# A change to a kernel

A Trainium2 kernel in raw Bass. Each change is traced through the code before it is run; then its result is given, and at the end why.

## The inputs

From the reference program:

~~~python
D_MODEL = 1024
BATCH = 1
SEQ = 256
DEPTH = 2
CONV_WIDTH = D_MODEL
CONV_K = 3
POOL_WIDTH = D_MODEL
POOL_GROUPS = 4
POOL_WINDOWS = (2, 4, 8, 16)
N_HEADS = 16
N_KV_HEADS = 4
HEAD_DIM = D_MODEL // N_HEADS
WINDOW = 128
BLOCK = 128
N_BUCKETS = 32
MAX_DISTANCE = 128
N_BRANCHES = 3
D_FF = -(-8 * D_MODEL // (3 * 256)) * 256
EPS = 1e-6
NEG_INF = -1e30
Q_WIDTH = N_HEADS * HEAD_DIM
KV_WIDTH = N_KV_HEADS * HEAD_DIM
IN_SIZES = (CONV_WIDTH, CONV_WIDTH, CONV_WIDTH, POOL_WIDTH, Q_WIDTH, KV_WIDTH, KV_WIDTH,
            D_MODEL, D_MODEL, D_MODEL)
IN_TOTAL = sum(IN_SIZES)
DEPTH_2 = 1
HG_HEADS = 4
HG_HD = 128
HG_WIDTH = HG_HEADS * HG_HD
HG_CHUNK = 64
NSA_HEADS = 8
NSA_KV_HEADS = 2
NSA_HD = 64
NSA_GROUP = NSA_HEADS // NSA_KV_HEADS
NSA_WIDTH = NSA_HEADS * NSA_HD
NSA_KV_WIDTH = NSA_KV_HEADS * NSA_HD
N_BRANCH = 3
CMP_BLOCK = 32
CMP_STRIDE = 16
CMP_HIDDEN = 256
SLC_BLOCK = 64
SLC_TOPK = 16
SLC_Q_CHUNK = 64
WIN = 512
WIN_Q_BLOCK = 128
ROPE_DIM = NSA_HD // 4
def setup_inputs(seed=0):
    out = dict(first_inputs(seed))
    for name, value in second_inputs(seed + 1).items():
        if name != "x":
            out[name + "_2"] = value
    return out
def setup_inputs(seed=0):
    import zlib
    import numpy as np
    out = dict(_drawn_inputs(seed))
    spreads = {}
    factors = {'pool_scale': 4.122,
     'attn_sink': 27.697,
     'g_ffn': 2.9,
     'g_final': 2.683,
     'norm1_g_2': 6.708,
     'hg_norm_g_2': 21.408,
     'q_norm_g_2': 91.269,
     'k_norm_g_2': 29.9,
     'pe_cmp_2': 200.0,
     'norm2_g_2': 19.899,
     'conv_b_2': 20.029}
    for name, (base, spread) in spreads.items():
        noise = np.random.default_rng([zlib.crc32(name.encode()), seed]).standard_normal(out[name].shape)
        drawn = base * np.exp(spread * noise) if base else spread * noise
        out[name] = __import__('jax').numpy.asarray(drawn.astype(out[name].dtype))
    for name, factor in factors.items():
        out[name] = (out[name] * factor).astype(out[name].dtype)
    return out
~~~

## The kernel

This version passes the check below. Parts that the changes do not touch are left out, as marked.

~~~python
from contextlib import ExitStack
import math
import numpy as np
import concourse.bass as bass
from concourse import mybir
F32 = mybir.dt.float32
F32R = mybir.dt.float32r
I32 = mybir.dt.int32
ALU = mybir.AluOpType
ACT = mybir.ActivationFunctionType
AX = mybir.AxisListType
P = 128
T = 256
NT = T // P
D = 1024
KT = D // P
L = 2
H1, KV1, HD = 16, 4, 64
# ... lines 19 to 28 left out
RING = 4
# ... lines 30 to 35 left out
NCMP = (T - 32) // 16 + 1
# ... lines 37 to 112 left out
def columns(widths):
# ... lines 114 to 118 left out
PARAMS, NPARAM = columns(
    [("layer", L * 48), ("b_ada", 48), ("norm1", 8), ("norm2", 8),
     ("lb", 2 * HG), ("g_cols", 4), ("pe", 32), ("w_cmp2k", 256), ("w_cmp2v", 128),
     ("conv_w2", 132), ("conv_b2", 44), ("w_ng", KT * 24)])
CONSTS, NCONST = columns(
    [("ident", P), ("causal", T), ("cmp_mask", NT * NCMP), ("any_valid", NT), ("inv_freq", 8), ("four", 2 * NCMP)])
NROWS = NHEADS * ROPE + P
def kernel_body(nc, x_in, stream, ada, params, consts, masks, positions, rel_bias,
                      onehot, inv_count, sink, bias_rows, rows_in, c_in, norm_rows, out):
    with ExitStack() as ctx:
        def sb(name, shape, dt=F32):
            return ctx.enter_context(nc.sbuf_tensor(name, shape, dt))
        def sem(name):
            return ctx.enter_context(nc.semaphore(name))
# ... lines 133 to 136 left out
        h = sb("h", [P, 2, KT, T], F32R)
        feed = sb("feed", [P, 2, KT, T], F32R)
        w_ng = sb("w_ng", [P, 2, KT * 24], F32R)
        sig = sb("sig", [P, 4, 2, T])
        xs = sig.rearrange("p a b t -> p (a b t)").rearrange("p (n d) -> p n d", n=NT)
# ... lines 142 to 145 left out
        var, dev, inv_dev, warm = (stats[:, 4 + 2 * i:6 + 2 * i] for i in range(4))
        var2, dev2, inv2 = (small[:, 4 + 2 * i:6 + 2 * i] for i in range(3))
        prm = sb("prm", [P, NPARAM])
        cst = sb("cst", [P, NCONST])
        spare = prm[:, PARAMS["w_ng"][0]:PARAMS["w_ng"][0] + PARAMS["w_ng"][1]]
        mod, mod_l = spare[:, 48:96], spare[:, 96:96 + ADA_L]
        gmod = spare[:, 120:136].rearrange("p (a b) -> p a b", a=2)
        sinks = sb("sinks", [P, L * H1])
        invc = sb("invc", [P, 4 * 16])
        rel_bias_sb = sb("rel_bias_sb", [33, H1])
# ... lines 156 to 181 left out
        merged = one(KT, T)
        bias_t = one(H1, 3 * P)
        qT = one(KT, T)
        kd = one(KV1, T)
        v1 = one(NT, T)
        S1 = one(2, 2, T)
# ... lines 188 to 197 left out
        onehot_sb = qT.rearrange("p a b -> p (a b)")[0:33, 0:512]
# ... lines 199 to 216 left out
        y = flat(hqq)[:, 0:NT * NHEADS * HD].rearrange("p (n h d) -> p n h d", n=NT, h=NHEADS)
        squares = flat(hEF)[:, 0:NT * (NQ + NK) * HD].rearrange("p (n h d) -> p n h d", n=NT, h=NQ + NK)
# ... lines 219 to 224 left out
        vcr = two(NT, 2, 2 * HD)
# ... lines 226 to 234 left out
        V4 = two(4, 2, HD)
# ... lines 236 to 249 left out
        junk = arena[:, 0:KT * T].rearrange("p (a t) -> p a t", a=4)
        moved = arena[:, D:D + 2 * T].rearrange("p (a t) -> p a t", a=2)
        junk2 = arena[:, 4 * KT * T:5 * KT * T].rearrange("p (a t) -> p a t", a=4)
        moved_tile = arena[:, 6144:6144 + NT * D].rearrange("p (n k t) -> p n k t", n=NT, k=KT)
        k_twice = PT.rearrange("p u h s -> p (u h s)").rearrange("p (n h a d) -> p n h a d", n=NT, h=KV1, a=2)
        beside = {"gate": feed.rearrange("p a k t -> p a (k t)"),
                  "v": v_beside[:, :, :], "nq": nq_beside[:, :, :]}
        final = stats[:, 12:16].rearrange("p (n a) -> p n a", n=NT)
        def split_of(x):
# ... lines 259 to 264 stand in the diff
            return bank[2 + kv][:, T:T + 4 * NCMP].rearrange("p (m a) -> p m a", m=2)
        def unit2(u):
            group, kind = divmod(u, 6)
            if kind < 2:
                return 0, kind, (2 * group, 2 * group + 1)
# ... lines 270 to 277 left out
        def prmc(name, a=0, n=None):
            at, w = PARAMS[name]
            return prm[:, at + a:at + (w if n is None else a + n)]
# ... lines 281 to 283 left out
        ident = cc("ident")
# ... lines 285 to 287 left out
        w_loaded = [sem(f"w_loaded{i}") for i in range(RING)]
        small_loaded = sem("small_loaded")
        tables_in = sem("tables_in")
        bias_loaded = sem("bias_loaded")
        x_loaded = [sem("x_loaded0"), sem("x_loaded1")]
# ... lines 293 to 298 stand in the diff
        bias_out = sem("bias_out")
        bias_in = sem("bias_in")
        c_loaded = sem("c_loaded")
        c_sig = sem("c_sig")
        row_loaded = sem("row_loaded")
# ... lines 304 to 308 left out
        xs_ready = sem("xs_ready")
        x_turned = sem("x_turned")
        std_ready = sem("std_ready")
        h_ready = sem("h_ready")
# ... lines 313 to 336 left out
        t_high = sem("t_high")
# ... lines 338 to 452 left out
        def _(sp):
            at_, w_ = CONSTS["ident"]
            n_ = L * 48
            assert PARAMS["layer"] == (0, n_) and at_ == 0
# ... lines 457 to 464 stand in the diff
            sp.dma_start(cst[:, w_:NCONST], consts[:, w_:NCONST]).then_inc(tables_in, 16)
            sp.dma_start(prm[:, n_:NPARAM], params[:, n_:NPARAM]).then_inc(tables_in, 16)
            for dst, src in ((sinks[:, :], sink.partition_broadcast(P)),
                             (invc[:, :], inv_count.partition_broadcast(P))):
                sp.dma_start(dst, src).then_inc(small_loaded, 16)
            sp.dma_start(ring[:, 3, :], stream[3]).then_inc(w_loaded[3], 16)
            looped = AT[L, "c1v", 1] // RING * RING
            with sp.Fori(1, looped // RING) as it:
                for s in range(RING):
                    src = stream[it * RING + s]
                    sp.wait_ge(wl_ready, it * (2 * RING) + 2 * (s + 1 - RING))
                    sp.dma_start(ring[:, s, :], src).then_inc(w_loaded[s], 16)
            for g in range(looped, NCHUNKS):
                sp.wait_ge(wl_ready, 2 * (g - RING + 1))
                if STREAM[g - RING] in UNSPLIT:
                    sp.wait_ge(cmp_used, UNSPLIT.index(STREAM[g - RING]) // 2 + 1)
                sp.dma_start(ring[:, g % RING, :], stream[g]).then_inc(w_loaded[g % RING], 16)
            for i, q in enumerate(QUARTERS["rows"]):
                sp.wait_ge(out_ready, i + 1)
                sp.dma_start(out[q[0] * P:(q[0] + 1) * P, q[1] * 2 * T:(q[1] + 1) * 2 * T], x_quarter(q)) \
                    .then_inc(out_done, 16)
            sp.wait_ge(out_done, 64)
        @block.gpsimd
        def _(pool):
            pool.wait_ge(bias_sb, 1)
            by_distance = S1.rearrange("p u h s -> p (u h s)")[0:H1, 0:SKEW]
            pool.dma_start(bias_dram.rearrange("(h q n) -> h q n", h=H1, q=SHIFTS)[:, :, 0:SKEW],
                           by_distance.unsqueeze(1).broadcast_to([H1, SHIFTS, SKEW])).then_inc(bias_out, 16)
            pool.wait_ge(bias_out, 16)
            for q0 in range(0, P, SHIFTS):
                pool.dma_start(bias_t[q0:q0 + SHIFTS], bass.AP(bias_dram.tensor, P - 1 - q0, [
                    [SKEW, SHIFTS], [SHIFTS * (SKEW + 1), H1], [1, 3 * P]])).then_inc(bias_in, 16)
# ... lines 497 to 501 left out
            for dst, src in ((rows_sb[:, :], rows_in.partition_broadcast(P)), (pair_mask[:, :, :], masks)):
                pool.dma_start(dst, src).then_inc(block2_loaded, 16)
# ... lines 504 to 506 left out
            for a in range(NADA):
                if a in row_at:
                    i = row_at[a]
                    pool.wait_ge(xs_ready, 4 * i + 4)
# ... lines 511 to 529 left out
        def _(pe):
            def chunk(x, w, part):
                return split_of(x)[:, part, :].rearrange("p (k n) -> p k n", n=w)
            def split_wait(x, half):
                pe.wait_ge(wl_ready, AT[x] * 2 + half + 1)
            def turn_tile(n, i, banks):
                for kt in range(KT):
                    if kt % 4 == 0:
                        pe.wait_ge(xs_ready, 4 * n + 2 * i + kt // 4 + 1)
                    mm = pe.transpose(bank[banks[kt // 4]][:, kt % 4 * P:(kt % 4 + 1) * P], xs[:, i, kt * P:(kt + 1) * P], ident)
                    if kt % 4 == 3:
# ... lines 541 to 552 stand in the diff
                pe.matmul(out_, a[0], b[0], start=first, stop=False)
                pe.matmul(out_, a[0], b[1], start=False, stop=False)
                return pe.matmul(out_, a[1], b[0], start=False, stop=last)
            def project(b, c, rhs, ready={}, at=0, kts=KT, parts=(0, 1)):
                w = [chunk(c, T, part) for part in range(2)]
                for m in parts:
                    for k in range(kts):
                        if m == 0 and k % 4 == 0:
                            split_wait(c, 1 if kts < KT else k // 4)
# ... lines 562 to 567 left out
            def project_rows(c, lhs, half, banks, ready={}, parts=(0, 1), ks=range(4)):
                k0 = 4 * half
                w = [chunk(c, 2 * T, part) for part in range(2)]
                for i in parts:
                    for k in ks:
# ... lines 573 to 576 left out
                        mm = product(bank[banks[i]], [lhs[:, part, k0 + k, i * P:(i + 1) * P] for part in range(2)],
                                     [w[part][:, k, :] for part in range(2)], k0 + k == 0, k0 + k == KT - 1)
                return mm
            def pairs_of(semaphore, base):
                return {2 * j: (semaphore, base + j + 1) for j in range(KT // 2)}
            def each_of(semaphore, base):
                return {k: (semaphore, base + k + 1) for k in range(KT)}
            def project_tokens(b, c, parts=(0, 1), kts=range(KT), ready={}):
                w = [chunk(c, T, part) for part in range(2)]
                for m in parts:
                    for k in kts:
# ... lines 588 to 591 left out
                        mm = product(bank[b][:, m * T:(m + 1) * T], [h[:, i, k, m * P:(m + 1) * P] for i in range(2)],
                                     [w[i][:, k, :] for i in range(2)], k == 0, k == KT - 1)
# ... lines 594 to 596 left out
            def down(c, j, parts=(0, 1), ks=range(2), halves_=range(2)):
                w = [chunk(c, D, part) for part in range(2)]
                for i in parts:
                    for k in ks:
                        if i == 0:
                            split_wait(c, k)
                        for n in halves_:
                            mm = product(bank[4 + 2 * i + n],
                                         [feed[:, part, 2 * (j % 2) + k, i * P:(i + 1) * P] for part in range(2)],
                                         [w[part][:, k, n * 2 * T:(n + 1) * 2 * T] for part in range(2)],
                                         j + k == 0, j == FJ - 1 and k == 1)
                return mm
            def two_token_jobs(names, bs, t, turned):
# ... lines 610 to 614 left out
                project_tokens(bs[1], (l, *second), (0,), range(4, KT))
                project_tokens(bs[0], (l, *first), (1,), ready=rows_in_).then_inc(job_done, 1)
                project_tokens(bs[1], (l, *second), (1,)).then_inc(job_done, 1)
            def turn_pairs(b, source):
                for m in range(2):
                    for i in range(NT):
                        mm = pe.transpose(bank[b][:, m * T + i * P:m * T + (i + 1) * P], source(m, i), ident)
                return mm
            pe.wait_ge(bias_loaded, 48)
            pe.matmul(bank[4][0:H1, :], rel_bias_sb[:, :], onehot_sb, start=True, stop=True).then_inc(bias_psum, 1)
            for l in range(L):
                def scores(i):
                    p, n = divmod(i, NT)
                    if i == 0:
                        pe.wait_ge(act_evac, l * len(ACT_JOBS) + act_count(("kd", 1)))
                    if i >= 1:
                        pe.wait_ge(s_read, l * UNITS1 + i)
                    for hh in range(2):
                        mm = pe.matmul(bank[4 + hh][:, 0:T],
                                       qT[hh * HD:(hh + 1) * HD, p, n * P:(n + 1) * P],
                                       kd[hh * HD:(hh + 1) * HD, p // 2, :], start=True, stop=True)
                    mm.then_inc(s_done, 1)
                def turn(i):
# ... lines 638 to 642 left out
                    for hh in range(2):
                        for s in range(2):
                            mm = pe.transpose(bank[6][:, (2 * hh + s) * P:(2 * hh + s + 1) * P],
                                              S1[:, i % 2, hh, s * P:(s + 1) * P], ident)
                    mm.then_inc(pt_done, 1)
                def values(p):
# ... lines 649 to 651 left out
                    for hh in range(2):
                        for s in range(2):
                            mm = pe.matmul(bank[7][hh * HD:(hh + 1) * HD, 0:T],
                                           v1[:, s, p // 2 * HD:(p // 2 + 1) * HD], PT[:, hh, s, :],
                                           start=(s == 0), stop=(s == 1))
                    mm.then_inc(pv_done, 1)
                for k, (name, j) in enumerate(LAYER_JOBS):
# ... lines 659 to 672 left out
                    elif name in ("v", "k"):
                        mm = project_tokens(b, c, ready={(0, k_): (h_ready, k_ + 1) for k_ in range(KT)} if name == "v" else {})
# ... lines 675 to 755 left out
            def rows(name, j, lhs, half, banks, ready={}, parts=(0, 1)):
# ... lines 757 to 767 left out
            def turn_q():
                pe.wait_ge(y_ready, 1)
                for i in range(NT):
                    for p in range(4):
                        mm = pe.transpose(bank[i][:, p * P:(p + 1) * P], y[:, i, 2 * p:2 * p + 2, :].rearrange("p h d -> p (h d)"), ident)
# ... lines 773 to 877 left out
            def hg_output():
                pe.wait_ge(level_read, HG_STEPS)
                pe.wait_ge(*release2(("hi", 1)))
                for hd in range(HG):
                    at = slice(hd * P, (hd + 1) * P)
# ... lines 883 to 886 left out
            def turn_hg():
                pe.wait_ge(ho_ready, 1)
                for hd in range(HG):
                    for i in range(NT):
                        mm = pe.transpose(bank[4 + hd // 2][:, hd % 2 * T + i * P:hd % 2 * T + (i + 1) * P],
                                          hF_rows[:, i, hd * P:(hd + 1) * P], ident)
# ... lines 893 to 902 left out
            rows("kk", 0, h, 0, (2, 3))
            rows("kk", 1, h, 1, (2, 3))
# ... lines 905 to 928 left out
            rows("hi", 0, h, 0, (4, 5), parts=(0,))
            scores2(1)
            rows("hi", 0, h, 0, (4, 5), parts=(1,))
            level(3)
            second_weights()
            rows("hi", 1, h, 1, (4, 5), parts=(0,))
            score_compressed()
            level(4)
            rows("hi", 1, h, 1, (4, 5), parts=(1,))
# ... lines 938 to 940 left out
            rows("hg", 0, h, 0, (4, 5), parts=(0,))
            turn2(1)
            rows("hg", 0, h, 0, (4, 5), parts=(1,))
# ... lines 944 to 947 left out
            rows("hg", 1, h, 1, (4, 5), parts=(0,))
            turn2(3)
            rows("hg", 1, h, 1, (4, 5), parts=(1,))
# ... lines 951 to 970 left out
            rows("out", 0, feed, 0, (4, 5), parts=(0,))
            turn2(10)
            rows("out", 0, feed, 0, (4, 5), parts=(1,))
            turn2(11)
            rows("out", 1, feed, 0, (6, 7), parts=(0,))
            values2(5)
            rows("out", 1, feed, 0, (6, 7), parts=(1,))
# ... lines 978 to 980 left out
            rows("out", 3, feed, 1, (6, 7))
            for k, (name, j) in enumerate(BLOCK2_JOBS):
# ... lines 983 to 989 left out
                first = each_of(h_ready, KT) if (name, j) == ("fa", 0) else {}
# ... lines 991 to 997 left out
        def _(act):
            for dst, src in ((rel_bias_sb[0:32, :], rel_bias), (rel_bias_sb[32:33, :], bias_rows), (onehot_sb, onehot)):
                act.dma_start(dst, src).then_inc(bias_loaded, 16)
            def split_high(x, halves_=(0, 1)):
# ... lines 1002 to 1007 left out
                for half in halves_:
                    n = slice(half * CHUNK // 2, (half + 1) * CHUNK // 2)
# ... lines 1010 to 1013 left out
            def square(k, order, i):
                q = QUARTERS[order][i]
                if k == 0:
                    act.wait_ge(x_loaded[q[0]], 16)
                act.wait_ge(x_ready, 4 * k + i + 1)
                act.activation(junk[:, i], x_quarter(q), ACT.Square, accum_out=sum_sq[:, q[0], q[1]:q[1] + 1]) \
                    .then_inc(sq_ready, 1)
            def deviation(k, i):
                act.wait_ge(var_ready, 2 * k + i + 1)
# ... lines 1023 to 1038 stand in the diff
                    act.copy(h[:, 0, 4 * a:4 * a + 4, i * P:(i + 1) * P], bank[banks[a]].rearrange("p (k t) -> p k t", k=4)) \
# ... lines 1040 to 1049 stand in the diff
                        act.activation(moved[:, kt % 2, :], src, ACT.Identity, bias=shift[:, kt:kt + 1],
                                       scale=g[:, kt:kt + 1]).then_inc(t_high, 1)
            def tile_moved(i, a, banks, g, shift):
                act.wait_ge(tile_turned, 4 * (2 * L - 1) + 2 * i + a + 1)
                for kt in range(4 * a, 4 * a + 4):
                    ins = act.activation(moved_tile[:, i, kt, :], bank[banks[a]][:, kt % 4 * P:(kt % 4 + 1) * P], ACT.Identity,
                                         bias=shift[:, kt:kt + 1], scale=g[:, kt:kt + 1])
                ins.then_inc(kt_moved, 1)
            act.wait_ge(x_ready, 4)
            def halves(b):
                return bank[b].rearrange("p (a b) -> p a b", a=2)
# ... lines 1061 to 1070 stand in the diff
                    split_high((0, "k", 0))
                def exps(i):
                    act.wait_ge(negmax, l * UNITS1 + i + 1)
                    for hh in range(2):
                        act.activation(S1[:, i % 2, hh, :], S1[:, i % 2, hh, :], ACT.Exp,
# ... lines 1076 to 1087 left out
                for k, (name, j) in enumerate(LAYER_JOBS):
                    if name == "gate" and j >= 2:
                        next_high((l, "down", j - 2))
                    src = halves(k % 4)
# ... lines 1092 to 1098 left out
                    if (name, j) in GATES:
# ... lines 1100 to 1102 left out
                        act.activation(sig[:, i % 4], src, ACT.Sigmoid) \
                            .then_inc(sig_ready if name == "gate" else act_evac, 1)
                    elif name == "q":
                        act.copy(qT[:, 2 * j:2 * j + 2, :], src).then_inc(act_evac, 1)
                    elif name == "k":
                        for i in range(NT):
                            e = act.copy(k_twice[:, i], src[:, i, :].rearrange("p (h d) -> p h d", h=KV1).unsqueeze(2)
                                         .broadcast_to([P, KV1, 2, HD]))
                        e.then_inc(act_evac, 1)
                    elif name == "kd":
                        act.copy(kd[:, 2 * j:2 * j + 2, :], src).then_inc(act_evac, 1)
                    elif name == "v":
                        act.copy(v1, src).then_inc(act_evac, 1)
                    elif name == "c":
                        if j >= 1:
                            act.wait_ge(dve_evac, l * len(DVE_JOBS) + dve_count(("x", j - 1)))
                        act.copy(stage, src).then_inc(act_evac, 1)
                    elif name == "u":
                        if j >= 1:
                            act.wait_ge(pm_ready, l * 4 + j)
                        act.copy(padded[:, :, PADW:PADW + T], src).then_inc(act_evac, 1)
                    if name == "wo" and j == 1:
                        load_sqrt()
                        next_high((l, "wo", 1))
                        square(2 * l + 1, "columns", 0)
                        square(2 * l + 1, "columns", 1)
                    if name == "wo" and j == 2:
                        square(2 * l + 1, "columns", 2)
                        deviation(2 * l + 1, 0)
                        next_high((l, "wo", 2))
                        tile_high_(2 * l, 0, (4, 5))
                        square(2 * l + 1, "columns", 3)
                        deviation(2 * l + 1, 1)
# ... lines 1136 to 1154 left out
                load_sqrt()
                if l + 1 < L:
                    square(2 * l + 2, "rows", 0)
                    square(2 * l + 2, "rows", 1)
                    deviation(2 * l + 2, 0)
                    next_high((l, "down", FJ - 2))
                    tile_high_(2 * l + 1, 0, (4, 5))
                    square(2 * l + 2, "rows", 2)
                    square(2 * l + 2, "rows", 3)
                    deviation(2 * l + 2, 1)
                    next_high((l, "down", FJ - 1))
                    tile_high_(2 * l + 1, 1, (6, 7))
            def final_squares(i, a):
                square(4, "rows", 2 * i + a)
                act.wait_ge(xg_ready, 2 * i + a + 1)
                act.activation(junk2[:, 2 * i + a], xs[:, i, a * 2 * T:(a + 1) * 2 * T], ACT.Square,
                               accum_out=final[:, i, a:a + 1]).then_inc(sq2_ready, 1)
            def final_roots(i):
                act.wait_ge(var_ready, 4 * L + i + 1)
                act.activation(inv_dev[:, i:i + 1], dev[:, i:i + 1], ACT.Sqrt).then_inc(std_ready, 1)
                act.wait_ge(var2_ready, i + 1)
                act.activation(dev2[:, i:i + 1], var2[:, i:i + 1], ACT.Sqrt, bias=eps_col, scale=1.0 / D).then_inc(std2_ready, 1)
# ... lines 1177 to 1193 left out
            act.activation(cosT, ang, ACT.Sin, scale=0.5).then_inc(trig, 1)
# ... lines 1195 to 1207 left out
            def forget(j, b):
                job_wait("hf", j)
                pairs = slice(2 * j, 2 * j + 2)
                act.activation(hsig[:, pairs, :], halves(b), ACT.Sigmoid)
                act.activation(hk[:, pairs, :], halves(b), ACT.Sigmoid, scale=-1.0).then_inc(act_evac, 1)
            def queries(j, b):
                job_wait("hq", j)
                pairs = slice(2 * j, 2 * j + 2)
# ... lines 1216 to 1246 left out
            for i in range(NT):
                act.activation(squares[:, i, 0:NQ, :], bank[i].rearrange("p (h d) -> p h d", d=HD), ACT.Square) \
# ... lines 1249 to 1251 left out
            act.activation(q_std, q_ss, ACT.Sqrt, bias=eps_col, scale=1.0 / HD).then_inc(qk_std, 1)
# ... lines 1253 to 1255 left out
            for i in range(NT):
                act.activation(squares[:, i, NQ:NQ + NK, :], bank[2 + i][:, 0:NK * HD].rearrange("p (h d) -> p h d", d=HD),
                               ACT.Square)
                act.copy(vcr[:, i].rearrange("p g (a d) -> p g a d", a=2),
                         bank[2 + i][:, NK * HD:512].rearrange("p (g d) -> p g d", g=2).unsqueeze(2).broadcast_to([P, 2, 2, HD])) \
# ... lines 1261 to 1263 left out
            act.activation(k_std, k_ss, ACT.Sqrt, bias=eps_col, scale=1.0 / HD).then_inc(qk_std, 1)
            act.wait_ge(qk_turned, 1)
            for i in range(NT):
                act.activation(qT2[:, :, i * P:(i + 1) * P], bank[i].rearrange("p (a t) -> p a t", a=4), ACT.Copy,
                               scale=prmc("g_cols", 0, 1)).then_inc(qk_ready, 1)
# ... lines 1269 to 1274 left out
            for i in range(NT):
                src, at = bank[2 + i].rearrange("p (a t) -> p a t", a=4), slice(i * P, (i + 1) * P)
                act.activation(kcd[:, :, at], src[:, 0:2, :], ACT.Copy, scale=prmc("g_cols", 1, 1))
                for br in range(2):
                    act.activation(ksw[:, br, at], src[:, 2 + br, :], ACT.Copy, scale=prmc("g_cols", 2 + br, 1))
# ... lines 1280 to 1315 left out
            for g in range(2):
                half, at = slice(g * HD, (g + 1) * HD), slice(g * NCMP, (g + 1) * NCMP)
                act.copy(kcmp[half, at], bank[2][half, at])
            for i in range(4):
                rows_ = slice(32 * i, 32 * i + 32)
                e = act.copy(V4[rows_, i], bank[2][rows_, HD:3 * HD].rearrange("p (g d) -> p g d", g=2))
# ... lines 1322 to 1368 left out
            act.activation(ho_dev, ho_ss, ACT.Sqrt, bias=eps_col, scale=1.0 / P).then_inc(ho_std, 1)
# ... lines 1370 to 1375 left out
            copy_turned2(10)
            split_high((L, "out", 2), halves_=(0,))
            copy_turned2(11)
            split_high((L, "out", 2), halves_=(1,))
# ... lines 1380 to 1386 stand in the diff
                if name not in ("fa", "fv"):
                    continue
                if name == "fa" and j >= 2:
                    next_high((L, "down", j - 2))
# ... lines 1391 to 1394 left out
                for m in range(2):
                    f = half * (FF // P) + 2 * j + m
                    e = act.activation(fy[:, half, m, :], halves(k % 4)[:, m, :], ACT.Identity,
                                       bias=prmc("conv_b2", f, 1), scale=prmc("conv_w2", 88 + f, 1))
# ... lines 1399 to 1404 left out
        def _(dve):
# ... lines 1406 to 1410 left out
            def stt(out_, a, s, b, op0=ALU.mult, op1=ALU.add):
                return dve.scalar_tensor_tensor(out_, a, s, b, op0, op1)
# ... lines 1413 to 1416 left out
            def split_low(x, half_=None):
                for half in range(2) if half_ is None else (half_,):
                    n = slice(half * CHUNK // 2, (half + 1) * CHUNK // 2)
# ... lines 1420 to 1432 left out
            def variance(k, order, i):
                dve.wait_ge(sq_ready, 4 * k + max(a for a in range(4) if QUARTERS[order][a][0] == i) + 1)
                dve.tensor_tensor(var[:, i:i + 1], sum_sq[:, i, 0:1], sum_sq[:, i, 1:2], ALU.add).then_inc(var_ready, 1)
            def rms(k, order):
                for i in range(NT):
                    variance(k, order, i)
# ... lines 1439 to 1450 stand in the diff
                for a in range(2):
                    part = slice(a * 2 * T, (a + 1) * 2 * T)
                    stt(xs[:, i, part], x[:, i, part], inv_dev[:, i:i + 1], gain[:, part], op1=ALU.mult).then_inc(xs_ready, 1)
            def tile_low(t, i, a, banks):
                at = slice(i * P, (i + 1) * P)
                dve.wait_ge(tile_high, 4 * t + 2 * i + a + 1)
                low(h[:, 1, 4 * a:4 * a + 4, at], bank[banks[a]].rearrange("p (k t) -> p k t", k=4),
                    h[:, 0, 4 * a:4 * a + 4, at]).then_inc(tile_ready, 1)
            def add_quarter(q, b):
                dve.tensor_tensor(x_quarter(q), x_quarter(q), bank[b], ALU.add).then_inc(x_ready, 1)
            def low_part(n, b0, g, shift=None, kts=range(KT)):
# ... lines 1462 to 1483 stand in the diff
                    split_low((0, "k", 0))
                def softmax_in(i):
                    p, n = divmod(i, NT)
                    u = i % 2
# ... lines 1488 to 1494 left out
                    for hh in range(2):
                        ins = dve.tensor_tensor_reduce(
                            S1[:, u, hh, :], bank[4 + hh][:, 0:T], bias_t[:, 2 * p + hh, k0:k0 + T], HD ** -0.5,
# ... lines 1498 to 1502 left out
                def softmax_out(i):
# ... lines 1504 to 1507 left out
                    for hh in range(2):
                        ins = dve.tensor_scalar(S1[:, u, hh, :], S1[:, u, hh, :], rd[:, u, hh:hh + 1], None, ALU.mult)
                    ins.then_inc(p_ready, 1)
                for k, (name, j) in enumerate(LAYER_JOBS):
# ... lines 1512 to 1515 left out
                    src = halves(k % 4)
                    pair = slice(2 * j, 2 * j + 2)
# ... lines 1518 to 1527 left out
                    if name == "x":
                        dve.wait_ge(act_evac, l * len(ACT_JOBS) + act_count(("c", j)))
                        dve.tensor_tensor(upad[:, :, 1:1 + T], src, stage, ALU.mult).then_inc(dve_evac, 1)
                        dve.wait_ge(dve_evac, l * len(DVE_JOBS) + dve_count(("x", j)))
                        for tap in range(3):
                            for m in range(2):
# ... lines 1534 to 1537 left out
                                else:
                                    ins = stt(y1[:, m, :], u_, w, y1[:, m, :])
                                if m:
                                    link(ins)
                    elif name == "b":
                        if j >= 1:
                            dve.wait_ge(yin_ready, l * 4 + j)
                        dve.tensor_tensor(tmp, src, y1, ALU.mult).then_inc(dve_evac, 1)
                        dve.wait_ge(dve_evac, l * len(DVE_JOBS) + dve_count(("b", j)))
                        split_value(feed, pair, tmp).then_inc(yin_ready, 1)
                    elif name == "u":
# ... lines 1549 to 1559 left out
                        for n, e in enumerate((slice(0, 8), slice(T - 8, T))):
# ... lines 1561 to 1564 left out
                        link(stt(tmp, cur[:, :, at:at + T], 1.0 / 2 ** (j + 1), u_, op1=ALU.subtract))
                        for n, e in enumerate((slice(0, 8), slice(T - 8, T))):
# ... lines 1567 to 1569 left out
                    elif name == "wa":
                        i = GATES.index(("ga", j))
                        dve.wait_ge(act_evac, l * len(ACT_JOBS) + act_count(("ga", j)))
                        dve.tensor_tensor(merged[:, pair, :], src, sig[:, i % 4], ALU.mult).then_inc(dve_evac, 1)
                    elif name == "wp":
                        i = GATES.index(("gp", j))
                        dve.wait_ge(act_evac, l * len(ACT_JOBS) + act_count(("gp", j)))
                        for m in range(2):
                            ins = stt(tmp[:, m, :], src[:, m, :], p_scale[:, 2 * j + m:2 * j + m + 1],
# ... lines 1579 to 1587 left out
                    elif name == "wt":
                        i = GATES.index(("gt", j))
                        dve.wait_ge(act_evac, l * len(ACT_JOBS) + act_count(("gt", j)))
                        dve.tensor_tensor(tmp, src, sig[:, i % 4], ALU.mult).then_inc(dve_evac, 1)
# ... lines 1592 to 1597 left out
                    elif (name, j) == ("wo", 2):
# ... lines 1599 to 1601 left out
                        variance(2 * l + 1, "columns", 0)
# ... lines 1603 to 1609 left out
                        variance(2 * l + 1, "columns", 1)
# ... lines 1611 to 1615 left out
                    elif name == "gate":
# ... lines 1617 to 1620 left out
                        dve.tensor_tensor(tmp, src, sig[:, i % 4], ALU.mult).then_inc(dve_evac, 1)
                    elif name == "up":
                        dve.wait_ge(dve_evac, l * len(DVE_JOBS) + dve_count(("gate", j)))
                        if j == 0:
                            dve.tensor_tensor(tmp, tmp, src, ALU.mult).then_inc(tok_ready, 1)
                            dve.wait_ge(tok_turned, l + 1)
                            split_value(feed, slice(0, 2), src).then_inc(act_ready, 1)
                            dve.wait_ge(act_ready, l * FJ + 1)
                            dve.sem_inc(dve_evac, 1)
                        else:
                            dve.tensor_tensor(tmp, tmp, src, ALU.mult).then_inc(dve_evac, 1)
# ... lines 1632 to 1634 left out
                            split_value(feed, slice(2 * (j % 2), 2 * (j % 2) + 2), tmp).then_inc(act_ready, 1)
# ... lines 1636 to 1688 left out
            def final_out(i):
# ... lines 1690 to 1703 left out
                for a in range(2):
                    part = slice(a * 2 * T, (a + 1) * 2 * T)
                    dve.tensor_scalar(xs[:, i, part], xs[:, i, part], inv2[:, one_], None, ALU.mult).then_inc(xs_ready, 1)
            def final_x(i):
                for a in range(2):
                    part = slice(a * 2 * T, (a + 1) * 2 * T)
# ... lines 1710 to 1821 left out
            def rope(at, count):
# ... lines 1823 to 1833 left out
                for i in range(NT):
                    for b, op in ((0, ALU.subtract), (1, ALU.add)):
                        part = y[:, i, heads, 8 * b:8 * b + 8]
# ... lines 1837 to 1848 left out
            def hidden_value(kv):
# ... lines 1850 to 1854 left out
                for m in range(2):
                    src, gate = (a[:, m, :].rearrange("p (g n) -> p g n", g=2).unsqueeze(2).broadcast_to([P, 2, 4, NCMP])
# ... lines 1857 to 1859 left out
            def compressed_in():
                dve.wait_ge(cmp_scored, 1)
                src = bank[3][:, 0:NT * 8 * NCMP].rearrange("p (n j g c) -> p n g j c", n=NT, j=4, g=2)
# ... lines 1863 to 2081 left out
            for k, (name, j) in enumerate(BLOCK2_JOBS):
                if name not in ("out", "fa", "fv"):
                    continue
                src = halves(k % 4)
# ... lines 2086 to 2114 left out
                if name == "fv":
# ... lines 2116 to 2121 left out
                    split_value(feed, slice(2 * (j % 2), 2 * (j % 2) + 2), fy[:, 0]).then_inc(act_ready, 1)
# ... lines 2123 to 2263 left out
~~~

## The check

Each version is built for the chip and then run in the instruction-level simulator with its race detector on. The run must end, and the outputs must be finite and agree with the reference within bounds. A version can fail by a data race, a semaphore race, a deadlock, NaN or inf, wrong values, a read of memory that it has not written, or a refusal by the build. The simulator fills memory that was never written with NaN and refuses most reads of bytes that still belong to an earlier tile.

## Change 1, to the kernel above

~~~diff
--- before.py
+++ after.py
@@ -259,6 +259,11 @@
             return beside[x[1]] if x in AHEAD else split[:, SLOT[x]]
         psum = ctx.enter_context(nc.psum_tensor("psum", [P, 8, 512], F32))
         bank = [psum[:, i, :] for i in range(8)]
+        first_bank = [2 + 4 * i for i in range(NT)]
+        def first_turned(kt):
+            return psum[:, first_bank[0] + kt // 4:8:4, kt % 4 * P:(kt % 4 + 1) * P]
+        def by_tile(a):
+            return a.rearrange("p (i t) -> p i t", i=NT)
         mod_dram = nc.dram_tensor("mod_rows", (2, D), F32, kind="Internal").ap()
         bias_dram = nc.dram_tensor("bias_by_distance", (H1 * SHIFTS * (SKEW + 1),), F32, kind="Internal").ap()
         def hid_psum(kv):
@@ -293,6 +298,7 @@
         block2_loaded = sem("block2_loaded")
         first_loaded = sem("first_loaded")
         first_tables = sem("first_tables")
+        first_params = sem("first_params")
         ada_loaded = [sem("ada_loaded0"), sem("ada_loaded1")]
         bias_psum = sem("bias_psum")
         bias_sb = sem("bias_sb")
@@ -457,8 +463,8 @@
             sp.dma_start(x[:, 0, :], x_in[0:P, :]).then_inc(x_loaded[0], 16)
             sp.dma_start(cst[:, 0:w_], consts[:, 0:w_]).then_inc(first_tables, 16)
             sp.dma_start(x[:, 1, :], x_in[P:T, :]).then_inc(x_loaded[1], 16)
-            sp.dma_start(prm[:, 0:n_], params[:, 0:n_]).then_inc(first_tables, 16)
             sp.dma_start(ring[:, 0, 0:CHUNK // 2], stream[0][:, 0:CHUNK // 2]).then_inc(first_loaded, 16)
+            sp.dma_start(prm[:, 0:n_], params[:, 0:n_]).then_inc(first_params, 16)
             sp.dma_start(ring[:, 0, CHUNK // 2:CHUNK], stream[0][:, CHUNK // 2:CHUNK]).then_inc(w_loaded[0], 16)
             for s in (1, 2):
                 sp.dma_start(ring[:, s, :], stream[s]).then_inc(w_loaded[s], 16)
@@ -541,12 +547,13 @@
                         mm.then_inc(tile_turned, 1)
             def turn_x(n, b0):
                 if n == 0:
-                    pe.wait_ge(first_tables, 32)
+                    pe.wait_ge(first_tables, 16)
                 for i in range(NT):
                     for kt in range(KT):
                         if kt % 4 == 0:
                             pe.wait_ge(xs_ready, 4 * n + 2 * i + kt // 4 + 1)
-                        mm = pe.transpose(bank[(b0 + kt) % 8][:, i * P:(i + 1) * P], xs[:, i, kt * P:(kt + 1) * P], ident)
+                        to = (first_turned(kt)[:, i, :] if n == 0 else bank[(b0 + kt) % 8][:, i * P:(i + 1) * P])
+                        mm = pe.transpose(to, xs[:, i, kt * P:(kt + 1) * P], ident)
                         if i == NT - 1:
                             mm.then_inc(x_turned, 1)
             def product(out_, a, b, first, last):
@@ -1023,16 +1030,15 @@
                 act.activation(dev[:, i:i + 1], var[:, i:i + 1], ACT.Sqrt, bias=eps_col, scale=1.0 / D).then_inc(std_ready, 1)
             def load_sqrt():
                 act.activation(warm[:, 0:1], eps_col, ACT.Sqrt)
-            def norm_stats(k, order):
+            def first_stats():
                 load_sqrt()
-                for i in range(4):
-                    square(k, order, i)
-                if k == 0:
-                    act.wait_ge(bias_psum, 1)
-                    act.activation(S1.rearrange("p u h s -> p (u h s)")[0:H1, 0:512], bank[4][0:H1, :], ACT.Copy,
-                                   scale=HD ** 0.5).then_inc(bias_sb, 1)
                 for i in range(NT):
-                    deviation(k, i)
+                    square(0, "rows", 2 * i)
+                    square(0, "rows", 2 * i + 1)
+                    deviation(0, i)
+                act.wait_ge(bias_psum, 1)
+                act.activation(S1.rearrange("p u h s -> p (u h s)")[0:H1, 0:512], bank[4][0:H1, :], ACT.Copy,
+                               scale=HD ** 0.5).then_inc(bias_sb, 1)
             def tile_high_(t, i, banks):
                 for a in range(2):
                     act.wait_ge(tile_turned, 4 * t + 2 * i + a + 1)
@@ -1040,10 +1046,11 @@
                         .then_inc(tile_high, 1)
             def high_part(n, b0, g, shift=None, kts=range(KT)):
                 for kt in kts:
-                    act.wait_ge(x_turned, KT * n + kt + 1)
+                    act.wait_ge(x_turned, KT * n + (kt // 4 * 4 + 4 if n == 0 else kt + 1))
                     src = bank[(b0 + kt) % 8][:, 0:T]
                     if shift is None:
-                        act.activation(h[:, 0, kt, :], src, ACT.Copy, scale=g[:, kt:kt + 1]).then_inc(t_high, 1)
+                        act.activation(by_tile(h[:, 0, kt, :]), first_turned(kt), ACT.Copy, scale=g[:, kt:kt + 1]) \
+                            .then_inc(t_high, 1)
                     else:
                         if kt >= 2:
                             act.wait_ge(h_ready, KT * n + kt - 1)
@@ -1061,10 +1068,10 @@
             for l in range(L):
                 g_mix, g_ffn, _, _ = layer_params(l)
                 if l == 0:
-                    norm_stats(0, "rows")
+                    first_stats()
                     act.wait_ge(first_loaded, 16)
                     act.copy(split_of((0, "v", 0))[:, 0, 0:CHUNK // 2], ring[:, 0, 0:CHUNK // 2]).then_inc(wh_ready, 1)
-                    act.wait_ge(first_tables, 32)
+                    act.wait_ge(first_params, 16)
                     high_part(0, 0, g_mix, kts=range(0, 4))
                     split_high((0, "v", 0), (1,))
                     high_part(0, 0, g_mix, kts=range(4, KT))
@@ -1380,7 +1387,11 @@
             copy_mix(1)
             split_high((L, "out", 3))
             split_high((L, "fa", 0))
-            norm_stats(5, "columns")
+            load_sqrt()
+            for i in range(4):
+                square(5, "columns", i)
+            for i in range(NT):
+                deviation(5, i)
             high_part(1, BJ["fa", 0] % 4, gmod[:, 1, :], mod[:, 24:32])
             next_high((L, "out", 3))
             for k, (name, j) in enumerate(BLOCK2_JOBS):
@@ -1439,12 +1450,11 @@
             def inverse(k, i):
                 dve.wait_ge(std_ready, 2 * k + i + 1)
                 link(dve.reciprocal(inv_dev[:, i:i + 1], dev[:, i:i + 1]))
-            def scaled(k):
-                for i in range(NT):
-                    inverse(k, i)
-                    for a in range(2):
-                        part = slice(a * 2 * T, (a + 1) * 2 * T)
-                        dve.tensor_scalar(xs[:, i, part], x[:, i, part], inv_dev[:, i:i + 1], None, ALU.mult).then_inc(xs_ready, 1)
+            def scaled(k, i):
+                inverse(k, i)
+                for a in range(2):
+                    part = slice(a * 2 * T, (a + 1) * 2 * T)
+                    dve.tensor_scalar(xs[:, i, part], x[:, i, part], inv_dev[:, i:i + 1], None, ALU.mult).then_inc(xs_ready, 1)
             def scaled_tile(k, i):
                 inverse(k, i)
                 dve.wait_ge(gain_in, 16 * k)
@@ -1462,22 +1472,24 @@
                 for kt in kts:
                     dve.wait_ge(t_high, KT * n + kt + 1)
                     if shift is None:
-                        stt(h[:, 1, kt, :], bank[(b0 + kt) % 8][:, 0:T], g[:, kt:kt + 1], h[:, 0, kt, :].bitcast(F32),
+                        stt(by_tile(h[:, 1, kt, :]), first_turned(kt), g[:, kt:kt + 1], by_tile(h[:, 0, kt, :]).bitcast(F32),
                             op1=ALU.subtract).then_inc(h_ready, 1)
                     else:
                         split_value(h, slice(kt, kt + 1), moved[:, kt % 2:kt % 2 + 1, :]).then_inc(h_ready, 1)
             def normalise(k, n, b0, order, g, shift=None):
                 rms(k, order)
-                scaled(k)
+                for i in range(NT):
+                    scaled(k, i)
                 low_part(n, b0, g, shift)
             for l in range(L):
                 g_mix, g_ffn, p_scale, conv_w = layer_params(l)
                 sink_sb = sinks[:, l * H1:(l + 1) * H1]
                 if l == 0:
-                    rms(0, "rows")
-                    scaled(0)
+                    for i in range(NT):
+                        variance(0, "rows", i)
+                        scaled(0, i)
                     split_low((0, "v", 0), 0)
-                    dve.wait_ge(first_tables, 32)
+                    dve.wait_ge(first_params, 16)
                     low_part(0, 0, g_mix, kts=range(0, 4))
                     split_low((0, "v", 0), 1)
                     low_part(0, 0, g_mix, kts=range(4, KT))
~~~

### Trace

1. The hunks in order.
   - `first_bank`, `first_turned(kt)` and `by_tile` are new views. They address PSUM banks 2, 3, 6, 7 and split 256 columns into 2x128.
   - Semaphore `first_params` is new.
   - The DMA of `prm[:, 0:n_]` moves behind the first half of ring slot 0 and increments `first_params`.
   - `turn_x` waits `first_tables` 16 instead of 32, and writes `first_turned(kt)[:, i, :]` for n == 0.
   - `norm_stats` becomes `first_stats`, with squares and roots interleaved per tile and the bias copy of bank 4 placed last.
   - `high_part` waits `x_turned` in groups of four for n == 0 and reads two banks.
   - Layer 0 on ACT calls `first_stats` and waits `first_params`.
   - Block 2 gets the old `norm_stats(5, ...)` inline.
   - `scaled` takes a tile index; `low_part` reads the new view; `normalise` loops over tiles.
   - Layer 0 on DVE interleaves `variance` with `scaled` and waits `first_params`.

2. The index arithmetic of `psum[:, first_bank[0] + kt // 4:8:4, kt % 4 * P:(kt % 4 + 1) * P]`, with `first_bank` = [2, 6].
   - kt = 0: slice 2:8:4 gives banks 2 and 6, columns 0:128.
   - kt = 3: the same banks, columns 384:512.
   - kt = 4: slice 3:8:4 gives banks 3 and 7, columns 0:128.
   - kt = 7: banks 3 and 7, columns 384:512.
   The shape is [128, 2, 128], and `[:, i, :]` is one 128x128 block inside one bank. The write is legal for PE. A reader steps four banks (2048 fp32) along the free dimension within its partition, and the partition stays in dim 0. `by_tile(h[:, 0, kt, :])` is also [128, 2, 128], so element (i, t) lands at token i*128+t as before. The `.bitcast(F32)` keeps four-byte elements. Shapes and values agree.

3. Do DMA semaphores still have unambiguous counts? `first_tables` now has one visible DMA, `cst[:, 0:w_]`, worth 16. PE needs only `ident`, which that DMA writes, and waits 16. `prm[:, 0:n_]` has its own semaphore worth 16, and both `high_part` on ACT and `low_part` on DVE follow `wait_ge(first_params, 16)`. The three printed waits for 32 are all changed, so no printed wait is left short. The new DMA position depends on nothing.

4. Does the interleaved statistics chain cycle? ACT runs squares 0 and 1 (`sq_ready` 2), then `deviation(0, 0)` waits `var_ready` 1. DVE runs `variance(0, "rows", 0)`. Its threshold is the last quarter of tile 0 plus one, and the output DMA and `final_squares`' `2 * i + a` use "rows" as tile-major, so the threshold is 2. DVE increments `var_ready`, ACT's root raises `std_ready` to 1, and DVE's `inverse(0, 0)` passes. DVE writes both halves of xs tile 0 (`xs_ready` 1, 2), then waits `sq_ready` 4 for tile 1. ACT squares 2 and 3 follow the first root and need only x. Then `var_ready` 2, `std_ready` 2 and `xs_ready` 4. The chain advances without a cycle. The DVE reads of x are ordered after `x_loaded` through ACT's wait, `sq_ready` and `std_ready`.

5. Does the later bias copy lose bank 4 to another writer? PE writes the bias into bank 4 before the layer loop. Formerly kt = 4 of `turn_x` also wrote bank 4, ordered behind the roots that followed the ACT copy. Now `turn_x` for n == 0 uses 2, 3, 6 and 7 only, so that old ordering is not needed. The next printed writer of bank 4, `scores(0)`, waits on `act_evac` of the kd job, which ACT increments after `first_stats`. ACT's `bias_psum` wait needs only the three ACT DMAs issued at its start, so it ends. The copy's target S1 is still announced to the Pool queue by `bias_sb`.

6. Can PE write a bank that ACT or DVE is reading? `x_turned` rises only for i = 1. At 4, bank 6 holds all four blocks, and bank 2 was finished during tile 0. ACT's threshold for kt 0..3 is `kt // 4 * 4 + 4` = 4. PE then continues into bank 7, while the readers hold 2 and 6. For kt 4..7 the threshold is 8, so banks 3 and 7 are complete. With the former threshold kt+1, ACT at kt = 0 would have read bank 6 during PE's kt = 1 write; the grouped wait closes that. DVE follows `t_high`, which ACT raises after the same wait.

7. Can the first projections overwrite banks 2 or 3 early? Job v is the first chunk (its split precedes k's) and goes to bank 0 under the `k % 4` choice the readers use. Its pass over m = 0 waits `h_ready` 1 to 8 for its eight k. At `h_ready` 8 DVE has read every block, and each DVE read followed ACT's read of that block. Later jobs on banks 1, 2 and 3 come after v on PE, so they follow all reads. Banks 6 and 7 are also written later.

8. Do ACT and DVE meet in one bank? ACT finishes kt = 0 and raises `t_high` to 1. DVE reads `first_turned(0)` in banks 2 and 6, while ACT may read `first_turned(1)` in the same banks. Formerly kt 0 and 1 were in different banks. No printed line orders these two reads. The Trainium skill's PSUM page says simultaneous ScalarE and VectorE reads of one bank and quadrant collide on the chip, even at disjoint columns. This is a genuine hazard on silicon. Both accesses are reads, no byte changes, and a data race needs a writer in the usual sense. The printed lines do not show whether the race detector counts read against read, so this step stays open as a risk.

9. The removed and shared helpers. The inline block-2 sequence repeats `load_sqrt`, four squares and two roots for k = 5, which is the old body without its k == 0 branch. `normalise` performs the same `rms` and then both tiles. For n = 1, `high_part` keeps threshold kt+1 and `bank[(b0 + kt) % 8]`; the printed n = 1 call passes a shift and so avoids `first_turned`.

10. Weighing. Counts, shapes, DMA readiness and every writer-reader order close. The riskiest new access is the two-bank read of `first_turned`. Against PE it is closed by `act.wait_ge(x_turned, KT * n + (kt // 4 * 4 + 4 if n == 0 else kt + 1))`. What stays open is ACT reading beside DVE in one bank: should the check treat that as a bank conflict, the failure would be B and would be met first. With no writer involved, a pass is the somewhat likelier forecast.

Verdict before the run: it passes the check (chance of passing: 58 in 100).

### Result

The version failed with a data race.

~~~text
PsumBankConflict: PSUM bank conflict (core 0): DVE READ(psum) and the earlier Activation READ(psum) both use PSUM bank 2, partitions 0-31, and nothing orders them: the earlier instruction is Activation instruction #16 and engine DVE is only synchronized with Activation instructions through #13.
Prior Instruction I-10813 : ACT Activation wait:S[x_turned]>=4 out=[dt.float32r@h_set+768:[[4096, 128], [1, 256]]] in=[dt.float32@psum_set+1408:[[4096, 128], [2048, 2], [1, 128]], 0, dt.float32@prm_set+3:[[956, 128], [1, 1]], 0] func=ActivationFunctionType.Copy  update:S[t_high]++1
Current Instruction I-12595 : DVE TensorScalarPtr wait:S[t_high]>=1 out=[dt.float32r@h_set+2048:[[4096, 128], [1, 256]]] in=[dt.float32@psum_set+1024:[[4096, 128], [2048, 2], [1, 128]], dt.float32@prm_set:[[956, 128], [1, 1]], dt.float32@h_set:[[4096, 128], [1, 256]]] op0=AluOpType.mult reverse0=False op1=AluOpType.subtract reverse1=False apply_transpose=False is_tensor_scalar_addr=False is_scalar_tensor_tensor=True is_tensor_tensor_scan=False negate_second_output=False  update:S[h_ready]++1
~~~

## Trying a fix

Step 8 of the trace found this fault. The Activation read at `psum_set+1408` is kt = 3 and the DVE read at `psum_set+1024` is kt = 0, both starting in bank 2. `S[t_high]>=1` orders DVE only behind ACT's kt = 0. Waiting for the whole group of four separates them by bank.

~~~diff
--- before.py
+++ after.py
@@ -1471,5 +1471,5 @@
             def low_part(n, b0, g, shift=None, kts=range(KT)):
                 for kt in kts:
-                    dve.wait_ge(t_high, KT * n + kt + 1)
+                    dve.wait_ge(t_high, KT * n + (kt // 4 * 4 + 4 if n == 0 else kt + 1))
                     if shift is None:
                         stt(by_tile(h[:, 1, kt, :]), first_turned(kt), g[:, kt:kt + 1], by_tile(h[:, 0, kt, :]).bitcast(F32),
~~~

DVE now starts banks 2 and 6 at `t_high` 4 and banks 3 and 7 at 8, when ACT has left each pair. ACT's first-layer `high_part` never waits on `h_ready`, so no cycle appears, and the first projection writes bank 0 until `h_ready` reaches 8. The n = 1 threshold keeps its value. The remaining risk is a second fault that the conflict hid, in left-out code that relied on the old order of the statistics or of the bias copy. Chance of passing: 88 in 100.

The patched version passed the check.

The run confirms the cause: with DVE waiting for `t_high` 4 and 8, the check found neither this conflict nor another. The patch cures the fault and keeps the two-bank views. It gives up the overlap of DVE with ACT's copies inside a group of four. The patched version was not run on a chip.

## Why change 1 failed

Two engines may not use one PSUM bank and quadrant unordered, even when both only read. The rule is on the Trainium skill's PSUM page, and the check enforces it. Before the change `bank[(b0 + kt) % 8]` gave each kt its own bank, so `t_high` at kt + 1 was enough. A chip would be harmed whenever the reads overlap: the page measures wrong data and status 1004. This kernel on a chip: not run.

The trace in hindsight. Step 8 found the place and gave the right rule, then set it aside: "a data race needs a writer in the usual sense". The page that it cited counts reads against reads, so that rule should have decided the open point. Step 10 then let "With no writer involved" carry the forecast.

Running `kts=range(0, 4)` by hand on ACT, with one `x_turned` value and no wait on `h_ready`, shows that ACT can be three blocks beyond DVE's wait. Step 6 checked only PE against the readers. Its ordering through `t_high` puts DVE at kt after ACT's copies up to that kt, and says nothing of ACT's later ones.

To carry over. When a change packs several blocks into one PSUM bank, pair every access by one engine with every access by another in the same bank and quadrant, reads against reads included, and require that each such pair is ordered, whichever blocks the two accesses belong to. A per-block semaphore orders the reader of block k after the other engine's blocks up to k, and by itself leaves that engine's later blocks unordered.
